# A change to a kernel

A Trainium2 kernel in Tile for eight cores. Each change is traced through the code before it is run; then its result is given, and at the end why.

## The inputs

From the reference program:

~~~python
D_MODEL = 2048
BATCH = 1
SEQ = 512
DEPTH = 1
N_META = 16
BLOCK_Q = 128
SB_HEADS = 8
SB_HEAD_DIM = 128
SB_WIDTH = SB_HEADS * SB_HEAD_DIM
DIFF_HEADS = 8
DIFF_QK_DIM = 64
DIFF_V_DIM = 2 * DIFF_QK_DIM
DIFF_QK_WIDTH = DIFF_HEADS * 2 * DIFF_QK_DIM
DIFF_WIDTH = DIFF_HEADS * DIFF_V_DIM
MIX_WIDTH = SB_WIDTH + DIFF_WIDTH
IN_SIZES = (SB_WIDTH, SB_WIDTH, SB_WIDTH, SB_WIDTH,
            DIFF_QK_WIDTH, DIFF_QK_WIDTH, DIFF_WIDTH, DIFF_WIDTH)
IN_WIDTH = 4 * SB_WIDTH + 2 * DIFF_QK_WIDTH + 2 * DIFF_WIDTH
ROPE_THETA = 500000.0
ROT_DIM = DIFF_QK_DIM // 4
RMS_EPS = 1e-6
SUBLN_EPS = 1e-5
kernel_name = "hybrid_stickbreak_diffattn_layer"
_drawn_inputs = setup_float32
def setup_float32(seed: int = 0) -> dict:
    key = jax.random.key(0)
    ks = jax.random.split(key, 13)
    f32 = jnp.float32
    x = jax.random.normal(ks[0], (BATCH, SEQ, D_MODEL), f32)
    meta = jax.random.normal(ks[1], (N_META, D_MODEL), f32)
    norm_w = 1.0 + 0.02 * jax.random.normal(ks[2], (DEPTH, D_MODEL), f32)
    w_in = jax.random.normal(ks[3], (DEPTH, D_MODEL, IN_WIDTH), f32) * D_MODEL ** -0.5
    q_norm_w = 1.0 + 0.02 * jax.random.normal(ks[4], (DEPTH, DIFF_QK_DIM), f32)
    k_norm_w = 1.0 + 0.02 * jax.random.normal(ks[5], (DEPTH, DIFF_QK_DIM), f32)
    lambda_q1 = 0.1 * jax.random.normal(ks[6], (DEPTH, DIFF_QK_DIM), f32)
    lambda_k1 = 0.1 * jax.random.normal(ks[7], (DEPTH, DIFF_QK_DIM), f32)
    lambda_q2 = 0.1 * jax.random.normal(ks[8], (DEPTH, DIFF_QK_DIM), f32)
    lambda_k2 = 0.1 * jax.random.normal(ks[9], (DEPTH, DIFF_QK_DIM), f32)
    subln_w = 1.0 + 0.02 * jax.random.normal(ks[10], (DEPTH, DIFF_V_DIM), f32)
    w_out = jax.random.normal(ks[11], (DEPTH, MIX_WIDTH, D_MODEL), f32) * MIX_WIDTH ** -0.5
    return {"x": x, "meta": meta, "norm_w": norm_w, "w_in": w_in,
            "q_norm_w": q_norm_w, "k_norm_w": k_norm_w,
            "lambda_q1": lambda_q1, "lambda_k1": lambda_k1,
            "lambda_q2": lambda_q2, "lambda_k2": lambda_k2,
            "subln_w": subln_w, "w_out": w_out}
def setup_float32(seed=0):
    import zlib
    import numpy as np
    out = dict(_drawn_inputs(seed))
    spreads = {}
    factors = {'norm_w': 3.761,
     'q_norm_w': 8.0,
     'k_norm_w': 8.0,
     'lambda_q1': 6.971,
     'lambda_k2': 8.0,
     'subln_w': 22.897}
    for name, (base, spread) in spreads.items():
        noise = np.random.default_rng([zlib.crc32(name.encode()), seed]).standard_normal(out[name].shape)
        drawn = base * np.exp(spread * noise) if base else spread * noise
        out[name] = __import__('jax').numpy.asarray(drawn.astype(out[name].dtype))
    for name, factor in factors.items():
        out[name] = (out[name] * factor).astype(out[name].dtype)
    return out
def setup_inputs():
    return {k: jnp.asarray(v).astype(jnp.bfloat16) for k, v in setup_float32(0).items()}
~~~

## The kernel

This version passes the check below.

~~~python
import math
from contextlib import ExitStack
import ml_dtypes
import numpy as np
from concourse import mybir
import concourse.bass as bass
from concourse.libnrt import PhysicalAddress, logical_to_physical_core_id, get_dma_mask_from_physical
AF = mybir.ActivationFunctionType
ALU = mybir.AluOpType
AX = mybir.AxisListType
BF = mybir.dt.bfloat16
FH = mybir.dt.float16
F32 = mybir.dt.float32
ORDER = """
D00 D01 C0 S00 S10 S20 S30 RB RB RB D10 KD DE0 D11 KD DE3 KD KS KS S21 DE1 DQ0 S01 S31 DQ0 DE2 DQ1 KD DW0 DW1 DQ0 S11 V20 SE2 DW3 SE3 DQ3 DQ3 SE1 SE0 DQ1 DW2 V10 DQ2 DQ3 DQ4 DQ1 V21 SS2 C1 KV DW4 DQ2 DQ2 SS2 DF0 VE2 C1 SS3 V00 TD0 SS3 SS1 DF3 DQ4 SS3 DF2 TD0 DF1 DQ4 TD3 SS2 V11 TD3 TD1 KV TD1 DF4 SS0 G20 SS2 SS3 SS0 SS1 TD2 Kd Kd TD2 V01 SD31 SD31 VE1 SD31 C1 G21 SS2 SS0 G30 SS3 GE2 SS0 SS1 SD30 KV VE0 SD30 G31 SS1 V30 KV SD30 W3 SD11 SD20 GE3 SD11 T30 V31 SD11 SS1 SD20 GE2 SD20 T30 SD21 GE3 VE3 T20 SD21 SD10 T31 G10 SD21 T20 T10 SD01 T31 PV3 SD10 SD10 W2 W1 T21 PV3 T21 SD01 G11 PV3 PV3 SD01 T10 SS0 T11 PV3 GE1 PV3 GE1 T11 SD00 SD00 SD00 PV2 PV3 PV3 T00 W0 PV1 PV2 PV3 PV2 G00 PV2 PV2 PV1 PV1 T00 PV1 PV1 T01 PV2 T01 PV1 G01 GE0 PV2 PV0 PV1 PV2 GE0 PV1 O30 PV2 PV0 PV0 O31 PV0 PV0 PV1 PV0 PV0 O31 O20 O21 PV0 O10 O11 O21 PV0 Y0 O00 O11 O01 O01 Y1
"""
def input_shard_spec():
    eight = ("core_a", "core_b", "hbm")
    return {"w_out": (None, None, eight), "x": (None, None, eight), "meta": (None, eight), "norm_w": (None, eight)}
def _consts():
    pos = np.arange(528, dtype=np.float64)
    inv = 500000.0 ** (-np.arange(0, 16, 2, dtype=np.float64) / 16)
    ang = pos[:, None] * inv[None, :]
    c, s = np.cos(ang), np.sin(ang)
    row = np.concatenate([c, c, -s, s], axis=1)
    tab = np.zeros((128, 5, 32), np.float32)
    for b in range(4):
        tab[:, b] = row[16 + 128 * b:16 + 128 * (b + 1)]
    tab[112:, 4] = row[:16]
    ident = np.eye(128, dtype=np.float32)
    q = np.arange(128)[:, None]
    k = np.arange(128)[None, :]
    m_sb = np.where(k < q, 0.0, 1.0).astype(np.float32)
    m_df = np.where(k <= q, 0.0, -1e30).astype(np.float32)
    cst = np.concatenate([ident, m_sb, m_df], axis=1)
    return tab.reshape(128, 160), cst.astype(ml_dtypes.bfloat16)
def kernel(tc, ins, outs):
    nc = tc.nc
    x, meta, w, wo, out = ins["x"], ins["meta"], ins["w_in"], ins["w_out"], outs[0]
    tab_np, cst_np = _consts()
    tab_d = nc.inline_tensor(tab_np)
    cst_d = nc.inline_tensor(cst_np)
    lam_init = 0.8 - 0.6 * math.exp(0.0)
    SEGS = [(4, 5), (0, 1), (2, 6), (3, 7)]
    with tc.sbuf_pool(name="sbuf", bufs=1) as pool, tc.sbuf_pool(name="work", bufs=2) as wk, \
            tc.psum_pool(name="pst", bufs=2) as pst, tc.psum_pool(name="psa", bufs=3) as psa, \
            tc.psum_pool(name="pss", bufs=1) as pss, tc.psum_pool(name="psm", bufs=1) as psm:
        pid = nc.sync.partition_id()
        xs = pool.tile([128, 4, 256], BF, name="xs")
        wt = pool.tile([128, 16, 8, 128], BF, name="wt")
        mt = pool.tile([128, 256], BF, name="mt")
        idt = pool.tile([128, 128], BF, name="idt")
        ident = idt[:]
        mk = pool.tile([128, 2, 528], BF, name="mk")
        idh = pool.tile([128, 128], FH, name="idh")
        tab = pool.tile([128, 5, 2, 16], F32, name="tab")
        nwb = pool.tile([128, 2], BF, name="nwb")
        wq = pool.tile([128, 2, 64], BF, name="wq")
        lv = pool.tile([128, 4, 64], BF, name="lv")
        sub = pool.tile([128, 1], BF, name="sub")
        subc = pool.tile([128, 1], F32, name="subc")
        Ss = [pool.tile([128, 17 + 128 * (b + 1)], F32, name=f"S{b}") for b in range(4)]
        wot = pool.tile([128, 16, 256], BF, name="wot")
        xv = x[0].rearrange("(b p) d -> p b d", p=128)
        wv = w[0].rearrange("(k p) (s c) -> p k s c", p=128, s=8)
        nc.scalar.dma_start(out=xs[:], in_=xv)
        nc.scalar.dma_start(out=ident, in_=cst_d[:, 0:128])
        nc.scalar.dma_start(out=nwb[:], in_=ins["norm_w"][0].rearrange("(j p) -> p j", p=128))
        nc.vector.memset(mt[:], 0.0)
        nc.scalar.dma_start(out=mt[112:128, :], in_=meta[:, :])
        def load_w(p, j):
            for g in SEGS[p]:
                nc.sync.dma_start(out=wt[:, j::2, g, :], in_=wv[:, j::2, g, bass.ds(pid * 128, 128)])
        def hold_w(p, j):
            for g in SEGS[p]:
                nc.gpsimd.memset(wt[0:1, j, g, 0:1], 0.0)
        mhalf = pool.tile([128, 8], F32, name="mhalf")
        half = pool.tile([128, 1], F32, name="half")
        nwT = pool.tile([128, 2], F32, name="nwT")
        xTm = pool.tile([128, 8, 32], FH, name="xTm")
        xm = [[pool.tile([128, 256], FH, name=f"xm{j}{h}") for h in range(2)] for j in range(2)]
        xmm = pool.tile([128, 2, 16], FH, name="xmm")
        xTp = [[pool.tile([128, 8, 256], FH, name=f"xTp{j}{h}") for h in range(2)] for j in range(2)]
        ssp = pool.tile([128, 5], F32, name="ssp")
        ssa = pool.tile([128, 8, 5], F32, name="ssa")
        mraw = pool.tile([128, 128], FH, name="mraw")
        mrawv = pool.tile([128, 2, 128], FH, name="mrawv")
        rrh = pool.tile([128, 5], FH, name="rrh")
        rrB = pool.tile([128, 512], F32, name="rrB")
        rrM = pool.tile([128, 16], F32, name="rrM")
        aws = [pool.tile([128, 240 + 128 * b + 16], BF, name=f"aw{b}") for b in range(4)]
        wws = [pool.tile([128, 240 + 128 * b + 16], BF, name=f"ww{b}") for b in range(4)]
        PARTS = {b: ((1, 2, 3, 4, 5, 6), (7,)) if b else ((1, 2), (3, 4, 5, 6), (7,)) for b in (3, 2, 1, 0)}
        yall = {b: [pool.tile([128, len(p), 256], BF, name=f"yall{b}{p[0]}") for p in PARTS[b]] for b in PARTS}
        ysem = {bp: 4 + i for i, bp in enumerate((b, p) for b in PARTS for p in PARTS[b])}
        qkB = [pool.tile([128, 2, 128], FH, name=f"qkB{b}") for b in range(5)]
        sbT = [[pool.tile([128, 256], FH, name=f"sbT{s}{h}") for h in range(2)] for s in range(2)]
        sbM = pool.tile([128, 16], FH, name="sbM")
        qkD = [pool.tile([128, 3, 128], FH, name=f"qkD{b}") for b in range(5)]
        raw = [pool.tile([128, 256], FH, name=f"raw{b}") for b in range(5)]
        rw = [pool.tile([128, 256], FH, name=f"rw{b}") for b in range(5)]
        wqk = pool.tile([128, 4, 64], BF, name="wqk")
        m4 = pool.tile([128, 8], F32, name="m4")
        m4e = pool.tile([128, 8], F32, name="m4e")
        vv = [pool.tile([128, 2, 128], BF, name=f"vv{b}") for b in range(5)]
        gss = [pool.tile([128, 4], F32, name=f"gss{b}") for b in range(5)]
        gse = [pool.tile([128, 4], F32, name=f"gse{b}") for b in range(5)]
        rst = [pool.tile([128, 4], F32, name=f"rst{b}") for b in range(5)]
        rr = pool.tile([128, 8], F32, name="rr")
        ms = pool.tile([128, 8], F32, name="ms")
        sst = pool.tile([128, 5], F32, name="sst")
        hr = pool.tile([128, 4], F32, name="hr")
        ls = pool.tile([128, 2], F32, name="ls")
        le = pool.tile([128, 2], F32, name="le")
        nlam = pool.tile([128, 1], F32, name="nlam")
        mps = psm.tile([128, 3, 16], F32, name="mps")
        acc1 = [psa.tile([128, 2, 256], F32, name="acc") for _ in range(2)]
        def wseg(k, p):
            a, b = SEGS[p]
            return wt[:, k, a:b + 1:(b - a), :]
        def xk(k, b):
            return xTp[k % 2][b // 2][:, k // 2, (b % 2) * 128:(b % 2 + 1) * 128]
        def xmk(k):
            return xTm[:, k // 2, (k % 2) * 16:(k % 2 + 1) * 16]
        ET = mybir.EngineType
        load_w(0, 0)
        order = ExitStack()
        order.enter_context(tc.manual_schedule(engines={ET.PE, ET.Activation, ET.DVE, ET.Pool, ET.SP}))
        warm = pool.tile([128, 512], BF, name="warm")
        nc.gpsimd.memset(warm[:], 0.0)
        wps = psa.tile([128, 512], F32, name="acc")
        def heat(n):
            for _ in range(n):
                nc.tensor.matmul(wps[:], warm[:, 0:128], warm[:], start=True, stop=True, skip_group_check=True)
        with tc.collective(replica_groups=[list(range(8))],
                           shared_outs=[t[:] for tt in xTp for t in tt] + [xTm[:], ssa[:]], sems=6) as cc:
            xsem = cc.sems
            def gather(i, dst, src):
                cc.remote_dma_broadcast_einops(dst, src, remote_sem=xsem[i], repeat="R p f -> S p R f")
                cc.wait_inc(xsem[i], 16, acquire=[dst])
            nc.scalar.preload_act_table_set("exp_and_others")
            nc.vector.tensor_copy(nwT[:], nwb[:])
            heat(4)
            for j in range(2):
                for h in range(2):
                    tp = pst.tile([128, 256], BF, name="tp")
                    for b in range(2):
                        nc.tensor.transpose(tp[:, b * 128:(b + 1) * 128], xs[:, 2 * h + b, j * 128:(j + 1) * 128], ident)
                    nc.vector.tensor_scalar_mul(xm[j][h][:], tp[:], nwT[:, j:j + 1])
            gather(0, xTp[0][0][:], xm[0][0][:])
            gather(1, xTp[0][1][:], xm[0][1][:])
            for b in range(4):
                jk = wk.tile([128, 256], BF, name="junka")
                nc.scalar.activation(jk[:], xs[:, b, :], AF.Square, accum_out=ssp[:, b:b + 1])
            jk = wk.tile([128, 256], BF, name="junka")
            nc.scalar.activation(jk[:], mt[:], AF.Square, accum_out=ssp[:, 4:5])
            tp = pst.tile([128, 2, 128], BF, name="tp")
            for j in range(2):
                nc.tensor.transpose(tp[:, j, :], mt[:, j * 128:(j + 1) * 128], ident)
            nc.vector.tensor_mul(xmm[:], tp[:, :, 112:128], nwT[:].unsqueeze(2).broadcast_to([128, 2, 16]))
            hold_w(1, 0)
            hold_w(0, 1)
            for tl in (mraw, mrawv):
                nc.gpsimd.memset(tl[:], 0.0)
            for b in range(4):
                nc.gpsimd.memset(qkD[b][0:64, 0, :], 0.0)
                nc.gpsimd.memset(qkD[b][64:128, 2, :], 0.0)
            nc.gpsimd.memset(mk[:, :, 0:400], 0.0)
            for tl in aws + wws:
                nc.gpsimd.memset(tl[:, 0:112], 0.0)
            for b in range(4):
                nc.gpsimd.memset(Ss[b][:, 16 + 128 * (b + 1):17 + 128 * (b + 1)], 1.0)
            gather(4, ssa[:], ssp[:])
            gather(5, xTm[:], xmm[:].rearrange("p j t -> p (j t)"))
            gather(2, xTp[1][0][:], xm[1][0][:])
            gather(3, xTp[1][1][:], xm[1][1][:])
            hold_w(1, 1)
            load_w(1, 0)
            load_w(0, 1)
            nc.sync.dma_start(out=wq[:, 0, :], in_=ins["q_norm_w"][0].partition_broadcast(128))
            nc.sync.dma_start(out=wq[:, 1, :], in_=ins["k_norm_w"][0].partition_broadcast(128))
            nc.sync.dma_start(out=tab[:].rearrange("p a b c -> p (a b c)"), in_=tab_d[:, :])
            load_w(1, 1)
            nc.sync.dma_start(out=mk[:, :, 400:528], in_=cst_d[:, 128:384].rearrange("p (s c) -> p s c", s=2))
            load_w(2, 0)
            for i, n in enumerate(["lambda_q1", "lambda_k1", "lambda_q2", "lambda_k2"]):
                nc.sync.dma_start(out=lv[:, i, :], in_=ins[n][0].partition_broadcast(128))
            nc.sync.dma_start(out=sub[:], in_=ins["subln_w"].rearrange("o p -> p o"))
            load_w(2, 1)
            load_w(3, 0)
            load_w(3, 1)
            nc.sync.dma_start(out=wot[:], in_=wo[0].rearrange("(t p) c -> p t c", p=128))
            for t_, v_ in ((mhalf, -0.5), (half, 0.5), (ms, 1.0)):
                nc.vector.memset(t_[:], v_)
            nc.vector.tensor_copy(idh[:], ident)
            nc.vector.tensor_reduce(sst[:], ssa[:].rearrange("p r c -> p c r"), AX.X, ALU.add)
            nc.vector.tensor_scalar(ms[:, 0:5], sst[:], 1.0 / 2048, 1e-6, ALU.mult, ALU.add)
            nc.gpsimd.tensor_tensor(rr[:, 0:5], ms[:, 0:5], mhalf[:, 0:5], ALU.pow)
            nc.vector.tensor_scalar_mul(m4[:], ms[:], 4.0 / 128)
            nc.vector.tensor_scalar_mul(m4e[:], ms[:], 4e-5)
            heat(5)
        acc = {}
        def proj(key, p, b, h):
            if h == 0:
                acc[key] = psa.tile([128, 256], F32, name="acc")
            for k in range(h, 16, 2):
                nc.tensor.matmul(acc[key][:], xk(k, b), wseg(k, p), start=(k == 0), stop=(k == 15))
        def D(j, h):
            for k in range(j, 16, 2):
                for b in (2 * h, 2 * h + 1):
                    nc.tensor.matmul(acc1[h][:, b % 2, :], xk(k, b), wseg(k, 0),
                                     start=(k == 0 and b % 2 == 0), stop=(k == 15), skip_group_check=True)
            yield
        def rope(v, b, n):
            t1 = wk.tile([128, n, 16], F32, name="t1")
            t2 = wk.tile([128, n, 2, 8], F32, name="t2")
            cb = tab[:, b, 0:1, :].broadcast_to([128, n, 16])
            sbt = tab[:, b, 1:2, :].broadcast_to([128, n, 16])
            nc.vector.tensor_mul(t1[:], v, cb)
            nc.vector.tensor_mul(t2[:], v.rearrange("p n (h e) -> p n h e", h=2)[:, :, ::-1, :],
                                 sbt.rearrange("p n (h e) -> p n h e", h=2))
            nc.vector.tensor_add(v, t1[:], t2[:].rearrange("p n h e -> p n (h e)"))
        def LO(b):
            return 0 if b < 4 else 2
        def DE(b):
            src = acc1[b // 2][:, b % 2, :]
            if b < 2:
                nc.scalar.activation(raw[b][:], src, AF.Copy, scale=rr[:, b:b + 1])
            else:
                nc.vector.tensor_scalar_mul(raw[b][:], src, rr[:, b:b + 1])
            yield
        def DQ(b):
            lo = LO(b)
            j = wk.tile([128, 256], F32, name="jg")
            nc.scalar.activation(j[:, lo * 64:], raw[b][:, lo * 64:], AF.Square)
            yield
            nc.vector.tensor_reduce(gss[b][:, lo:4], j[:, lo * 64:].rearrange("p (g d) -> p g d", d=64), AX.X, ALU.add)
            yield
            nc.gpsimd.tensor_scalar(gse[b][:, lo:4], gss[b][:, lo:4], 1.0 / 64, 1e-6, ALU.mult, ALU.add)
            nc.gpsimd.tensor_tensor(rst[b][:, lo:4], gse[b][:, lo:4], mhalf[:, lo:4], ALU.pow)
            yield
        def DW(b):
            lo = LO(b)
            nc.vector.tensor_mul(rw[b][:, lo * 64:], raw[b][:, lo * 64:],
                                 wqk[:, lo:4, :].rearrange("p g d -> p (g d)"))
            yield
        def DF(b):
            qkb = qkB[b][:].rearrange("p s (c d) -> p (s c) d", c=2)
            lo = LO(b)
            nc.vector.tensor_mul(qkb[:, lo:4, :], rw[b][:, lo * 64:].rearrange("p (g d) -> p g d", d=64),
                                 rst[b][:, lo:4].unsqueeze(2).broadcast_to([128, 4 - lo, 64]))
            rope(qkb[:, lo:4, 0:16], b, 4 - lo)
            yield
        def C0():
            nc.vector.tensor_scalar_mul(wqk[:, 0:2, :], wq[:, 0:1, :].broadcast_to([128, 2, 64]), 0.125)
            nc.vector.tensor_copy(wqk[:, 2:4, :], wq[:, 1:2, :].broadcast_to([128, 2, 64]))
            nc.vector.tensor_scalar_mul(hr[:], rr[:, 0:4], 0.5)
            yield
        def C1():
            nc.vector.tensor_scalar_mul(subc[:], sub[:], 1.0 - lam_init)
            lj = wk.tile([128, 2, 64], F32, name="lj")
            for i in range(2):
                nc.vector.scalar_tensor_tensor(lj[:, i, :], lv[:, 2 * i, :], 1.0, lv[:, 2 * i + 1, :], ALU.mult,
                                               ALU.mult, accum_out=ls[:, i:i + 1])
            yield
            nc.scalar.activation(le[:], ls[:], AF.Exp)
            yield
            nc.vector.tensor_sub(nlam[:], le[:, 1:2], le[:, 0:1])
            nc.vector.tensor_scalar_add(nlam[:], nlam[:], -lam_init)
            yield
        sacc = {}
        def RB():
            nc.vector.tensor_copy(rrh[:], rr[:, 0:5])
            yield
            tp = pst.tile([128, 512], F32, name="tp")
            for b in range(4):
                nc.tensor.matmul(tp[:, b * 128:(b + 1) * 128], rrh[:, b:b + 1].broadcast_to([128, 128]), idh[:],
                                 start=True, stop=True, skip_group_check=True)
            nc.tensor.matmul(mps[:, 2, :], rrh[:, 4:5].broadcast_to([128, 128]), idh[:, 112:128], start=True, stop=True,
                             skip_group_check=True)
            yield
            nc.scalar.copy(rrB[:], tp[:])
            nc.scalar.copy(rrM[:], mps[:, 2, :])
            yield
        def S(c, j):
            i, h = c // 2, c % 2
            if h == 0 and j == 0:
                sacc[i] = pss.tile([128, 2, 256], F32, name="sacc", offset=0) if i else \
                    psa.tile([128, 2, 256], F32, name="acc")
            for k in range(j, 16, 2):
                nc.tensor.matmul(sacc[i][:, h, :], wt[:, k, i, :], xTp[j][h][:, k // 2, :],
                                 start=(k == 0 and h == 0), stop=(k == 15), skip_group_check=True)
            yield
        def SE(c):
            i, h = c // 2, c % 2
            nc.vector.tensor_mul(sbT[i][h][:], sacc[i][:, h, :], rrB[:, h * 256:(h + 1) * 256])
            yield
        def TD(b):
            tp = pst.tile([128, 2, 128], FH, name="tp")
            for s in range(2):
                nc.tensor.transpose(tp[:, s, :], qkB[b][:, s, :], idh[:])
            yield
            nc.scalar.copy(qkD[b][:, 1, :], tp[:, 1, :])
            nc.scalar.copy(qkD[b][64:128, 0, :], tp[64:128, 0, :])
            nc.scalar.copy(qkD[b][0:64, 2, :], tp[0:64, 0, :])
            yield
        def KD():
            for k in range(16):
                nc.tensor.matmul(mps[:, 0, :], wt[:, k, 5, :], xmk(k), start=(k == 0), stop=(k == 15),
                                 skip_group_check=True)
            yield
            nc.vector.tensor_copy(mraw[:, 112:128], mps[:, 0, :])
            yield
            mnp = pst.tile([128, 128], FH, name="tp")
            nc.tensor.transpose(mnp[:], mraw[:], idh[:])
            yield
            nc.scalar.activation(raw[4][:, 128:256], mnp[:], AF.Copy, scale=rr[:, 4:5])
            yield
        def Kd():
            tp = pst.tile([128, 128], FH, name="tp")
            nc.tensor.transpose(tp[:], qkB[4][:, 1, :], idh[:])
            yield
            nc.scalar.copy(qkD[4][:, 1, 112:128], tp[:, 112:128])
            yield
        def KS():
            for k in range(16):
                nc.tensor.matmul(mps[:, 1, :], wt[:, k, 1, :], xmk(k), start=(k == 0), stop=(k == 15),
                                 skip_group_check=True)
            yield
            nc.vector.tensor_mul(sbM[:], mps[:, 1, :], rrM[:])
            yield
        def KV():
            mps2 = psm.tile([128, 3, 16], F32, name="mps")
            for s in (0, 1):
                for k in range(16):
                    nc.tensor.matmul(mps2[:, s, :], wt[:, k, SEGS[2][s], :], xmk(k), start=(k == 0),
                                     stop=(k == 15), skip_group_check=True)
            yield
            nc.vector.tensor_copy(mrawv[:, :, 112:128], mps2[:, 0:2, :])
            yield
            mnp = pst.tile([128, 2, 128], FH, name="tp")
            for s in range(2):
                nc.tensor.transpose(mnp[:, s, :], mrawv[:, s, :], idh[:])
            yield
            nc.scalar.activation(vv[0][:], mnp[:], AF.Copy, scale=rr[:, 4:5])
            yield
        def V(b, h):
            proj(("v", b), 2, b, h)
            yield
        def VE(b):
            nc.scalar.activation(vv[b + 1][:], acc[("v", b)][:].rearrange("p (s c) -> p s c", s=2), AF.Copy,
                                 scale=rr[:, b:b + 1])
            yield
        scn = [0]
        e5s, es, ss = {}, {}, {}
        def scores(b, lq, km, kf):
            n = 128 * (b + 1)
            if b == 3:
                sc = pss.tile([128, 1024], F32, name=f"scw{scn[0]}", offset=0)
                o = 496
            else:
                sc = pss.tile([128, 512], F32, name=f"sc{scn[0]}", offset=2048 * (scn[0] % 2))
                o = 0
            scn[0] += 1
            nc.tensor.matmul(sc[:, o:o + 16], lq, km, start=True, stop=(b == 3),
                             skip_group_check=True)
            for c in range(b + 1):
                nc.tensor.matmul(sc[:, o + 16 + c * 128:o + 144 + c * 128], lq, kf(c),
                                 start=(b == 3 and c == 0), stop=True, skip_group_check=True)
            return sc[:, o:o + 16 + n]
        def sbk(i, b):
            return sbT[i][b // 2][:, (b % 2) * 128:(b % 2 + 1) * 128]
        def SS(b):
            L = 16 + 128 * (b + 1)
            S_ = Ss[b]
            sc = scores(b, sbk(0, b), sbM[:], lambda c: sbk(1, c))
            yield
            t = wk.tile([128, 528], F32, name="t")
            nc.scalar.activation(t[:, 0:L], sc, AF.Tanh, scale=-0.5 / math.sqrt(128.0))
            yield
            kp = wk.tile([128, 528], F32, name="kp")
            nc.scalar.activation(kp[:, 0:L], t[:, 0:L], AF.Identity, scale=0.5, bias=half[:])
            yield
            nc.vector.tensor_tensor_scan(out=S_[:, 0:L][:, ::-1], data0=kp[:, 0:L][:, ::-1],
                                         data1=mk[:, 0, 528 - L:528][:, ::-1], initial=1.0,
                                         op0=ALU.mult, op1=ALU.max)
            yield
            nc.gpsimd.tensor_tensor(aws[b][:, 112:112 + L], S_[:, 1:L + 1], S_[:, 0:L], ALU.subtract)
            yield
        def SD(b, c):
            L = 16 + 128 * (b + 1)
            sc = scores(b, qkD[b][:, 2 - 2 * c, :], qkD[4][:, 1, 112:128], lambda i: qkD[i][:, 1, :])
            yield
            mx = wk.tile([128, 1], F32, name="mx")
            sm = wk.tile([128, 528], F32, name=f"sm{c}")
            nc.vector.tensor_tensor_reduce(sm[:, 0:L], sc, mk[:, 1, 528 - L:528], -1.0, 3e38, ALU.add, ALU.min, mx[:])
            yield
            e = es[b, c] = wk.tile([128, 528], BF, name=f"e{c}")
            s = ss[b, c] = wk.tile([128, 1], F32, name=f"s{c}")
            nc.scalar.activation(e[:, 0:L], sm[:, 0:L], AF.Exp, scale=-1.0, bias=mx[:], accum_out=s[:])
            yield
        def W(b):
            L = 16 + 128 * (b + 1)
            ri = wk.tile([128, 1], F32, name="ri")
            nc.vector.reciprocal(ri[:], ss[b, 1][:])
            cf = wk.tile([128, 1], F32, name="cf")
            nc.vector.scalar_tensor_tensor(cf[:], ss[b, 0][:], nlam[:], ri[:], ALU.mult, ALU.mult)
            e5 = e5s[b] = pool.tile([128, 1], F32, name=f"e5{b}")
            nc.vector.scalar_tensor_tensor(e5[:], ss[b, 0][:], m4e[:, b:b + 1], ss[b, 0][:], ALU.mult, ALU.mult)
            nc.vector.scalar_tensor_tensor(wws[b][:, 112:112 + L], es[b, 1][:, 0:L], cf[:], es[b, 0][:, 0:L],
                                           ALU.mult, ALU.add)
            yield
        gates = [pool.tile([128, 256], F32, name=f"gates{b}") for b in range(4)]
        mixT = [pool.tile([128, 256], BF, name=f"mixT{b}") for b in range(4)]
        mixall = [pool.tile([128, 8, 256], BF, name=f"mixall{b}") for b in range(4)]
        yb = [pool.tile([128, 256], BF, name=f"yb{b}") for b in range(4)]
        sTs, ys = {}, {}
        def G(b, h):
            proj(("g", b), 3, b, h)
            yield
        def GE(b):
            a = acc[("g", b)]
            tg = wk.tile([128, 256], F32, name="tg")
            nc.scalar.activation(tg[:], a[:], AF.Tanh, scale=hr[:, b:b + 1])
            yield
            nc.vector.scalar_tensor_tensor(gates[b][:], tg[:], 1.0, a[:], ALU.add, ALU.mult)
            yield
        def T(b, vi):
            src = (aws, wws)[vi][b]
            tp = pst.tile([128, 5, 128], BF, name="tp")
            sT = sTs[b, vi] = wk.tile([128, 5, 128], BF, name=f"sT{vi}")
            n = b + 2
            for c in range(n):
                nc.tensor.transpose(tp[:, c, :], src[:, c * 128:(c + 1) * 128], ident)
            yield
            if vi == 0:
                nc.vector.tensor_copy(sT[:, 0:n, :], tp[:, 0:n, :])
            else:
                nc.scalar.copy(sT[:, 0:n, :], tp[:, 0:n, :])
            yield
        def PV(b):
            n = b + 2
            o = psa.tile([128, 256], F32, name="acc")
            for vi in (1, 0):
                for c in range(n):
                    nc.tensor.matmul(o[:, vi * 128:(vi + 1) * 128], sTs[b, vi][:, c, :], vv[c][:, vi, :],
                                     start=(c == 0), stop=(c == n - 1))
            yield
            mix = wk.tile([128, 256], BF, name="mix")
            jo = wk.tile([128, 128], F32, name="jo")
            os_ = wk.tile([128, 1], F32, name="os")
            nc.scalar.activation(jo[:], o[:, 128:256], AF.Square, accum_out=os_[:])
            yield
            oe = wk.tile([128, 1], F32, name="oe")
            nc.vector.scalar_tensor_tensor(oe[:], os_[:], m4[:, b:b + 1], e5s[b][:], ALU.mult, ALU.add)
            yield
            ro = wk.tile([128, 1], F32, name="ro")
            nc.gpsimd.tensor_tensor(ro[:], oe[:], mhalf[:, 0:1], ALU.pow)
            yield
            nc.vector.scalar_tensor_tensor(mix[:, 0:128], o[:, 0:128], hr[:, b:b + 1], gates[b][:, 0:128],
                                           ALU.mult, ALU.mult)
            yield
            nc.vector.scalar_tensor_tensor(mix[:, 128:256], o[:, 128:256], ro[:], gates[b][:, 128:256],
                                           ALU.mult, ALU.mult)
            yield
            tp = pst.tile([128, 2, 128], BF, name="tp")
            for j in range(2):
                nc.tensor.transpose(tp[:, j, :], mix[:, j * 128:(j + 1) * 128], ident)
            yield
            nc.vector.tensor_copy(mixT[b][:, 0:128], tp[:, 0, :])
            nc.vector.tensor_scalar_mul(mixT[b][:, 128:256], tp[:, 1, :], subc[:])
            yield
            if b != 0:
                share(b)
            yield
        def share(b):
            cc.remote_dma_broadcast_einops(mixall[b][:], mixT[b][:], remote_sem=sems[b], repeat="R p f -> S p R f")
            cc.wait_inc(sems[b], 16, acquire=[mixall[b][:]])
        def Y(i):
            for arm in tc.SwitchCoreId(engines=[ET.Pool], n=128):
                rank = arm.logical % 8
                root = arm.logical - rank
                cores = [logical_to_physical_core_id(root + r, arm.node_id_4) for r in range(8)]
                pa = PhysicalAddress.from_phys(cores[0], node_id=arm.node_id_4)
                for b in ((3,), (2, 1, 0))[i]:
                    if rank == 0:
                        for p, t in zip(PARTS[b], yall[b]):
                            cc.wait_inc(sems[ysem[b, p]], sum(bin(get_dma_mask_from_physical(cores[r], cores[0])).count("1")
                                                              for r in p), acquire=[t[:]])
                    else:
                        (p, t), = [(p, t) for p, t in zip(PARTS[b], yall[b]) if rank in p]
                        cc.remote_dma(t[:, rank - p[0], :], yb[b][:], remote_sem=sems[ysem[b, p]], pid=pa.pnc,
                                      routing_id=pa.rid,
                                      dma_engine_mask=get_dma_mask_from_physical(int(arm) % 128, cores[0]))
                if i == 0:
                    share(0)
            yield
        def O(b, h):
            if h == 0:
                ys[b] = psa.tile([128, 256], F32, name="acc")
            for i in range(h * 8, h * 8 + 8):
                j, r = i // 8, i % 8
                nc.tensor.matmul(ys[b][:], mixall[b][:, r, j * 128:(j + 1) * 128], wot[:, j * 8 + r, :],
                                 start=(i == 0), stop=(i == 15))
            yield
            if h == 1:
                nc.vector.tensor_add(yb[b][:], ys[b][:], xs[:, b, :])
                nc.scalar.dma_start(out=out[0, b * 128:(b + 1) * 128, 0:256], in_=yb[b][:])
                yield
        units = {f.__name__: f for f in (D, DE, DQ, DW, DF, C0, C1, RB, S, SE, TD, KD, Kd, KS, KV, V, VE, SS, SD, W, G, GE,
                                         T, PV, O, Y)}
        live = {}
        def emit(text):
            for word in text.split():
                if word not in live:
                    name = word.rstrip("0123456789") if word not in units else word
                    live[word] = units[name](*map(int, word[len(name):]))
                next(live[word], None)
        with tc.collective(replica_groups=[list(range(8))],
                           shared_outs=[t[:] for t in sum(yall.values(), mixall)], sems=13) as cc:
            sems = cc.sems
            heat(3)
            emit(ORDER)
        order.close()
        with tc.If(pid == 0):
            for b in (3, 2, 1, 0):
                for p, t in zip(PARTS[b], yall[b]):
                    nc.sync.dma_start(out=out[0, b * 128:(b + 1) * 128, p[0] * 256:(p[-1] + 1) * 256],
                                      in_=t[:].rearrange("p r c -> p (r c)"))
~~~

## The check

Each version is built for the chip and then run in the instruction-level simulator with its race detector on. The run must end, and the outputs must be finite and agree with the reference within bounds. A version can fail by a data race, a semaphore race, a deadlock, NaN or inf, wrong values, a read of memory that it has not written, or a refusal by the build. The simulator fills memory that was never written with NaN and refuses most reads of bytes that still belong to an earlier tile. Tile gives a tile its slot at its first write; tiles of one tag take their slots in the order in which the code first writes them, while other ready work may be reordered; a deadlock over slots is found when the kernel is built.

## Change 1, to the kernel above

~~~diff
--- before.py
+++ after.py
@@ -12,7 +12,7 @@
 FH = mybir.dt.float16
 F32 = mybir.dt.float32
 ORDER = """
-D00 D01 C0 S00 S10 S20 S30 RB RB RB D10 KD DE0 D11 KD DE3 KD KS KS S21 DE1 DQ0 S01 S31 DQ0 DE2 DQ1 KD DW0 DW1 DQ0 S11 V20 SE2 DW3 SE3 DQ3 DQ3 SE1 SE0 DQ1 DW2 V10 DQ2 DQ3 DQ4 DQ1 V21 SS2 C1 KV DW4 DQ2 DQ2 SS2 DF0 VE2 C1 SS3 V00 TD0 SS3 SS1 DF3 DQ4 SS3 DF2 TD0 DF1 DQ4 TD3 SS2 V11 TD3 TD1 KV TD1 DF4 SS0 G20 SS2 SS3 SS0 SS1 TD2 Kd Kd TD2 V01 SD31 SD31 VE1 SD31 C1 G21 SS2 SS0 G30 SS3 GE2 SS0 SS1 SD30 KV VE0 SD30 G31 SS1 V30 KV SD30 W3 SD11 SD20 GE3 SD11 T30 V31 SD11 SS1 SD20 GE2 SD20 T30 SD21 GE3 VE3 T20 SD21 SD10 T31 G10 SD21 T20 T10 SD01 T31 PV3 SD10 SD10 W2 W1 T21 PV3 T21 SD01 G11 PV3 PV3 SD01 T10 SS0 T11 PV3 GE1 PV3 GE1 T11 SD00 SD00 SD00 PV2 PV3 PV3 T00 W0 PV1 PV2 PV3 PV2 G00 PV2 PV2 PV1 PV1 T00 PV1 PV1 T01 PV2 T01 PV1 G01 GE0 PV2 PV0 PV1 PV2 GE0 PV1 O30 PV2 PV0 PV0 O31 PV0 PV0 PV1 PV0 PV0 O31 O20 O21 PV0 O10 O11 O21 PV0 Y0 O00 O11 O01 O01 Y1
+D00 D01 C0 S00 S10 S20 S30 RB RB RB D10 KD DE0 D11 KD DE3 KD KS KS S21 DE1 DQ0 S01 S31 DQ0 DE2 DQ1 KD DW0 DW1 DQ0 S11 V20 SE2 DW3 SE3 DQ3 DQ3 SE1 SE0 DQ1 DW2 V10 DQ2 DQ3 DQ4 DQ1 V21 SS2 C1 KV DW4 DQ2 DQ2 SS2 DF0 VE2 C1 SS3 V00 TD0 SS3 SS1 DF3 DQ4 SS3 DF2 TD0 DF1 DQ4 TD3 SS2 V11 TD3 TD1 KV TD1 DF4 SS0 G10 G30 SS2 SS3 SS0 SS1 TD2 Kd Kd TD2 V01 SD31 G11 SD31 VE1 SD31 C1 SS2 SS0 SS3 SS0 SS1 SD30 GE1 G31 GE3 GE1 KV VE0 SD30 SS1 V30 GE3 GE1 KV SD30 W3 SD11 SD20 SD11 T30 V31 SD11 SS1 SD20 SD20 T30 SD21 VE3 T20 SD21 SD10 T31 SD21 T20 T10 SD01 T31 G00 G20 TM3 TM3 PV3 SD10 SD10 W2 W1 T21 PV3 T21 G01 G21 GE0 GE2 GE0 SD01 PV3 PV3 SD01 T10 SS0 T11 PV3 PV3 T11 SD00 SD00 SD00 TM2 TM2 PV2 GE2 GE0 PV3 PV3 T00 W0 TM1 TM1 PV1 PV2 PV3 PV2 PV2 PV2 PV1 PV1 T00 PV1 PV1 T01 PV2 T01 PV1 PV2 TM0 TM0 PV0 PV1 PV2 PV1 O30 PV2 PV0 PV0 O31 PV0 PV0 PV1 PV0 PV0 O31 O20 O21 PV0 O10 O11 O21 PV0 Y0 O00 O11 O01 O01 Y1
 """
 def input_shard_spec():
     eight = ("core_a", "core_b", "hbm")
@@ -84,12 +84,11 @@
         ssp = pool.tile([128, 5], F32, name="ssp")
         ssa = pool.tile([128, 8, 5], F32, name="ssa")
         mraw = pool.tile([128, 128], FH, name="mraw")
-        mrawv = pool.tile([128, 2, 128], FH, name="mrawv")
+        mrawv = pool.tile([128, 2, 2, 16], FH, name="mrawv")
         rrh = pool.tile([128, 5], FH, name="rrh")
         rrB = pool.tile([128, 512], F32, name="rrB")
         rrM = pool.tile([128, 16], F32, name="rrM")
-        aws = [pool.tile([128, 240 + 128 * b + 16], BF, name=f"aw{b}") for b in range(4)]
-        wws = [pool.tile([128, 240 + 128 * b + 16], BF, name=f"ww{b}") for b in range(4)]
+        aw = [pool.tile([128, 2, 16 + 128 * (b + 1)], BF, name=f"aw{b}") for b in range(4)]
         PARTS = {b: ((1, 2, 3, 4, 5, 6), (7,)) if b else ((1, 2), (3, 4, 5, 6), (7,)) for b in (3, 2, 1, 0)}
         yall = {b: [pool.tile([128, len(p), 256], BF, name=f"yall{b}{p[0]}") for p in PARTS[b]] for b in PARTS}
         ysem = {bp: 4 + i for i, bp in enumerate((b, p) for b in PARTS for p in PARTS[b])}
@@ -102,7 +101,8 @@
         wqk = pool.tile([128, 4, 64], BF, name="wqk")
         m4 = pool.tile([128, 8], F32, name="m4")
         m4e = pool.tile([128, 8], F32, name="m4e")
-        vv = [pool.tile([128, 2, 128], BF, name=f"vv{b}") for b in range(5)]
+        vv = [pool.tile([128, 2, 128], BF, name=f"vv{b}") for b in range(4)]
+        vm = pool.tile([32, 2, 128], BF, name="vm")
         gss = [pool.tile([128, 4], F32, name=f"gss{b}") for b in range(5)]
         gse = [pool.tile([128, 4], F32, name=f"gse{b}") for b in range(5)]
         rst = [pool.tile([128, 4], F32, name=f"rst{b}") for b in range(5)]
@@ -166,8 +166,6 @@
                 nc.gpsimd.memset(qkD[b][0:64, 0, :], 0.0)
                 nc.gpsimd.memset(qkD[b][64:128, 2, :], 0.0)
             nc.gpsimd.memset(mk[:, :, 0:400], 0.0)
-            for tl in aws + wws:
-                nc.gpsimd.memset(tl[:, 0:112], 0.0)
             for b in range(4):
                 nc.gpsimd.memset(Ss[b][:, 16 + 128 * (b + 1):17 + 128 * (b + 1)], 1.0)
             gather(4, ssa[:], ssp[:])
@@ -336,19 +334,20 @@
                     nc.tensor.matmul(mps2[:, s, :], wt[:, k, SEGS[2][s], :], xmk(k), start=(k == 0),
                                      stop=(k == 15), skip_group_check=True)
             yield
-            nc.vector.tensor_copy(mrawv[:, :, 112:128], mps2[:, 0:2, :])
-            yield
-            mnp = pst.tile([128, 2, 128], FH, name="tp")
-            for s in range(2):
-                nc.tensor.transpose(mnp[:, s, :], mrawv[:, s, :], idh[:])
-            yield
-            nc.scalar.activation(vv[0][:], mnp[:], AF.Copy, scale=rr[:, 4:5])
+            for i in (0, 1):
+                nc.vector.tensor_mul(mrawv[:, i, i, :], mps2[:, i, :], rrM[:])
+            yield
+            mnp = pst.tile([32, 2, 128], FH, name="tp")
+            for i in range(2):
+                nc.tensor.transpose(mnp[:, i, :], mrawv[:, i].rearrange("p s t -> p (s t)"), idh[:])
+            yield
+            nc.scalar.copy(vm[:], mnp[:])
             yield
         def V(b, h):
             proj(("v", b), 2, b, h)
             yield
         def VE(b):
-            nc.scalar.activation(vv[b + 1][:], acc[("v", b)][:].rearrange("p (s c) -> p s c", s=2), AF.Copy,
+            nc.scalar.activation(vv[b][:], acc[("v", b)][:].rearrange("p (s c) -> p s c", s=2), AF.Copy,
                                  scale=rr[:, b:b + 1])
             yield
         scn = [0]
@@ -385,7 +384,7 @@
                                          data1=mk[:, 0, 528 - L:528][:, ::-1], initial=1.0,
                                          op0=ALU.mult, op1=ALU.max)
             yield
-            nc.gpsimd.tensor_tensor(aws[b][:, 112:112 + L], S_[:, 1:L + 1], S_[:, 0:L], ALU.subtract)
+            nc.gpsimd.tensor_tensor(aw[b][:, 0, :], S_[:, 1:L + 1], S_[:, 0:L], ALU.subtract)
             yield
         def SD(b, c):
             L = 16 + 128 * (b + 1)
@@ -407,46 +406,76 @@
             nc.vector.scalar_tensor_tensor(cf[:], ss[b, 0][:], nlam[:], ri[:], ALU.mult, ALU.mult)
             e5 = e5s[b] = pool.tile([128, 1], F32, name=f"e5{b}")
             nc.vector.scalar_tensor_tensor(e5[:], ss[b, 0][:], m4e[:, b:b + 1], ss[b, 0][:], ALU.mult, ALU.mult)
-            nc.vector.scalar_tensor_tensor(wws[b][:, 112:112 + L], es[b, 1][:, 0:L], cf[:], es[b, 0][:, 0:L],
+            nc.vector.scalar_tensor_tensor(aw[b][:, 1, :], es[b, 1][:, 0:L], cf[:], es[b, 0][:, 0:L],
                                            ALU.mult, ALU.add)
             yield
-        gates = [pool.tile([128, 256], F32, name=f"gates{b}") for b in range(4)]
+        gates = [pool.tile([128, 256], F32, name=f"gates{i}") for i in range(4)]
         mixT = [pool.tile([128, 256], BF, name=f"mixT{b}") for b in range(4)]
         mixall = [pool.tile([128, 8, 256], BF, name=f"mixall{b}") for b in range(4)]
         yb = [pool.tile([128, 256], BF, name=f"yb{b}") for b in range(4)]
-        sTs, ys = {}, {}
-        def G(b, h):
-            proj(("g", b), 3, b, h)
-            yield
-        def GE(b):
-            a = acc[("g", b)]
+        sTs, sTm, ys = {}, {}, {}
+        def G(i, j):
+            h = i % 2
+            if j == 0:
+                acc["g", i] = psa.tile([128, 256], F32, name="acc")
+            a = acc["g", i]
+            for k in range(j, 16, 2):
+                if i < 2:
+                    nc.tensor.matmul(a[:], wt[:, k, 3, :], xTp[j][h][:, k // 2, :], start=(k == 0), stop=(k == 15))
+                else:
+                    for b in range(2):
+                        nc.tensor.matmul(a[:, b * 128:(b + 1) * 128], xk(k, 2 * h + b), wt[:, k, 7, :],
+                                         start=(k == 0 and b == 0), stop=(k == 15), skip_group_check=True)
+            yield
+        def GE(i):
+            h = i % 2
+            a = acc["g", i]
             tg = wk.tile([128, 256], F32, name="tg")
-            nc.scalar.activation(tg[:], a[:], AF.Tanh, scale=hr[:, b:b + 1])
-            yield
-            nc.vector.scalar_tensor_tensor(gates[b][:], tg[:], 1.0, a[:], ALU.add, ALU.mult)
+            if i < 2:
+                gp = wk.tile([128, 256], F32, name="gp")
+                nc.vector.tensor_mul(gp[:], a[:], rrB[:, h * 256:(h + 1) * 256])
+                yield
+                nc.scalar.activation(tg[:], gp[:], AF.Tanh, scale=0.5)
+                a = gp
+            else:
+                for b in range(2):
+                    cols = slice(b * 128, (b + 1) * 128)
+                    nc.scalar.activation(tg[:, cols], a[:, cols], AF.Tanh, scale=hr[:, 2 * h + b:2 * h + b + 1])
+            yield
+            nc.vector.scalar_tensor_tensor(gates[i][:], tg[:], 1.0, a[:], ALU.add, ALU.mult)
             yield
         def T(b, vi):
-            src = (aws, wws)[vi][b]
-            tp = pst.tile([128, 5, 128], BF, name="tp")
-            sT = sTs[b, vi] = wk.tile([128, 5, 128], BF, name=f"sT{vi}")
-            n = b + 2
+            tp = pst.tile([128, 4, 128], BF, name="tp")
+            sT = sTs[b, vi] = wk.tile([128, 4, 128], BF, name=f"sT{vi}")
+            n = b + 1
             for c in range(n):
-                nc.tensor.transpose(tp[:, c, :], src[:, c * 128:(c + 1) * 128], ident)
+                nc.tensor.transpose(tp[:, c, :], aw[b][:, vi, 16 + c * 128:144 + c * 128], ident)
             yield
             if vi == 0:
                 nc.vector.tensor_copy(sT[:, 0:n, :], tp[:, 0:n, :])
             else:
                 nc.scalar.copy(sT[:, 0:n, :], tp[:, 0:n, :])
             yield
+        def TM(b):
+            tp = pst.tile([32, 128], BF, name="tp")
+            sT = sTm[b] = wk.tile([32, 128], BF, name="sTm")
+            nc.tensor.transpose(tp[:], aw[b][:, :, 0:16], ident)
+            yield
+            nc.scalar.copy(sT[:], tp[:])
+            yield
         def PV(b):
-            n = b + 2
+            n = b + 1
             o = psa.tile([128, 256], F32, name="acc")
-            for vi in (1, 0):
-                for c in range(n):
-                    nc.tensor.matmul(o[:, vi * 128:(vi + 1) * 128], sTs[b, vi][:, c, :], vv[c][:, vi, :],
-                                     start=(c == 0), stop=(c == n - 1))
-            yield
-            mix = wk.tile([128, 256], BF, name="mix")
+            for c in range(n):
+                nc.tensor.matmul(o[:, 128:256], sTs[b, 1][:, c, :], vv[c][:, 1, :], start=(c == 0), stop=False,
+                                 skip_group_check=True)
+            nc.tensor.matmul(o[:, 128:256], sTm[b][:], vm[:, 1, :], start=False, stop=True, skip_group_check=True)
+            for c in range(n):
+                nc.tensor.matmul(o[:, 0:128], vv[c][:, 0, :], sTs[b, 0][:, c, :], start=False, stop=False,
+                                 skip_group_check=True)
+            nc.tensor.matmul(o[:, 0:128], vm[:, 0, :], sTm[b][:], start=False, stop=True, skip_group_check=True)
+            yield
+            mix = wk.tile([128, 128], BF, name="mix")
             jo = wk.tile([128, 128], F32, name="jo")
             os_ = wk.tile([128, 1], F32, name="os")
             nc.scalar.activation(jo[:], o[:, 128:256], AF.Square, accum_out=os_[:])
@@ -457,18 +486,15 @@
             ro = wk.tile([128, 1], F32, name="ro")
             nc.gpsimd.tensor_tensor(ro[:], oe[:], mhalf[:, 0:1], ALU.pow)
             yield
-            nc.vector.scalar_tensor_tensor(mix[:, 0:128], o[:, 0:128], hr[:, b:b + 1], gates[b][:, 0:128],
-                                           ALU.mult, ALU.mult)
-            yield
-            nc.vector.scalar_tensor_tensor(mix[:, 128:256], o[:, 128:256], ro[:], gates[b][:, 128:256],
-                                           ALU.mult, ALU.mult)
-            yield
-            tp = pst.tile([128, 2, 128], BF, name="tp")
-            for j in range(2):
-                nc.tensor.transpose(tp[:, j, :], mix[:, j * 128:(j + 1) * 128], ident)
-            yield
-            nc.vector.tensor_copy(mixT[b][:, 0:128], tp[:, 0, :])
-            nc.vector.tensor_scalar_mul(mixT[b][:, 128:256], tp[:, 1, :], subc[:])
+            h, cols = b // 2, slice(b % 2 * 128, b % 2 * 128 + 128)
+            nc.vector.scalar_tensor_tensor(mixT[b][:, 0:128], o[:, 0:128], 0.5, gates[h][:, cols], ALU.mult, ALU.mult)
+            yield
+            nc.vector.scalar_tensor_tensor(mix[:], o[:, 128:256], ro[:], gates[2 + h][:, cols], ALU.mult, ALU.mult)
+            yield
+            tp = pst.tile([128, 128], BF, name="tp")
+            nc.tensor.transpose(tp[:], mix[:], ident)
+            yield
+            nc.vector.tensor_scalar_mul(mixT[b][:, 128:256], tp[:], subc[:])
             yield
             if b != 0:
                 share(b)
@@ -508,7 +534,7 @@
                 nc.scalar.dma_start(out=out[0, b * 128:(b + 1) * 128, 0:256], in_=yb[b][:])
                 yield
         units = {f.__name__: f for f in (D, DE, DQ, DW, DF, C0, C1, RB, S, SE, TD, KD, Kd, KS, KV, V, VE, SS, SD, W, G, GE,
-                                         T, PV, O, Y)}
+                                         T, TM, PV, O, Y)}
         live = {}
         def emit(text):
             for word in text.split():
~~~

### Trace

1. Diff hunks in order.
 - `ORDER`: G words now mean (i, j), GE has three stages for i < 2, TM words are added, and G and GE words move. This touches `psa` tag "acc" (3 slots), `pst` tag "tp" (2 slots) and the orders of PE, ScalarE and VectorE.
 - `mrawv` becomes [128, 2, 2, 16]; `aws`/`wws` become `aw[b]` [128, 2, L]; `vv` has 4 tiles; `vm` [32, 2, 128] is new; the zero padding memsets go.
 - KV scales by `rrM` and transposes to [32, 2, 128]; VE writes `vv[b]`.
 - SS and W write `aw[b]` planes 0 and 1.
 - G/GE: i < 2 is the transposed stick-breaking gate, i >= 2 the diff gate for two blocks.
 - T has n = b + 1; TM is new; PV accumulates both halves in one bank with one `start=True`, and stick-breaking leaves it already transposed.
 - `units` gains TM.

2. KV. `nc.vector.tensor_mul(mrawv[:, i, i, :], mps2[:, i, :], rrM[:])` fills the diagonal 16 columns. The kept loop `for tl in (mraw, mrawv): nc.gpsimd.memset(tl[:], 0.0)` zeroes the rest. There is one PSUM input and one SBUF input. `rrM` comes from the third RB, long before KV. After the transpose, rows 0-15 of `vm[:, 0]` hold stick-breaking values and rows 16-31 zero; `vm[:, 1]` is the reverse. Every byte of `vm` is written.

3. `aw`. For b = 0, L = 144; for b = 3, L = 528. SS writes all L of plane 0 and W all L of plane 1. T reads 16 + c*128 to 144 + c*128, at most 528. TM reads `aw[b][:, :, 0:16]`, 2 x 16 = 32 columns, into [32, 128]. The removed memsets served only the padding, which no read now touches. Whether the builder's `transpose` accepts a three-dimensional input against a two-dimensional output is not decided by the printed lines.

4. PV's bank. Does `start=False` on `o[:, 0:128]` add to stale data? The first matmul, c = 0, is `start=True` on `o[:, 128:256]` over 128 partitions. The Trainium skill's PSUM page says this clears the bits of the whole 2 KiB bank over the written quadrants. Columns 0:128 therefore overwrite first and add afterwards, and n >= 1 always gives that first matmul. Orientation: `vv[c][:, 0, :]` as lhsT and `sTs[b, 0]` as rhs give [v, q], matching a G(0/1) gate of [column, token].

5. Gate arithmetic. Stick-breaking: `gp` = a*rr, tanh(0.5 gp), (tanh+1)*gp, times 0.5 in PV, equals g*sigmoid(g). Before, `hr` = 0.5 rr carried the same factors. Diff keeps scale `hr` and the ro path. Token columns `h*256` and `cols` agree for b = 0..3. The values close.

6. Slots of "acc": `psa` has bufs=3. Are there ever four tiles live? Running the words by hand:
 - `wps` ends at `heat(3)`. D00 and D01 take `acc1`, S00 takes `sacc[0]`: 3 live.
 - DE0, DE3, DE1, DE2 finish `acc1`. V20 opens V2. SE1 and SE0 finish `sacc[0]`. V10 opens V1: V2, V1.
 - VE2 ends V2, then V00 opens V0: V1, V0.
 - V11 only completes V1's matmuls; its reader VE1 has not been emitted.
 - "DF4 SS0 G10 G30": G10 runs `acc["g", 1] = psa.tile(...)`: V1, V0, G1, 3 live. G30 runs the same line for i = 3: a fourth tile.

7. Can a slot be free at G30's first matmul?
 - V0 still needs V01 on PE, emitted after G30, then VE0.
 - G1 needs G11 on PE, after G30, then GE1.
 - V1 needs only VE1 on ScalarE, so that is the one candidate. The words after G30 are "SS2 SS3 SS0 SS1 TD2 Kd Kd TD2 V01 SD31 G11 SD31 VE1".

8. Could VE1 run on ScalarE while PE waits at G30? `tc.manual_schedule(engines={ET.PE, ET.Activation, ...})` names both engines, so both follow emission order. Before VE1, ScalarE has the second Kd, `nc.scalar.copy(qkD[4][:, 1, 112:128], tp[:, 112:128])`. It reads a `tp` filled by the first Kd's `nc.tensor.transpose`, which stands on PE behind G30. The second TD2 likewise copies what its first stage transposes behind G30. The Trainium skill's TensorE page says only LDWEIGHTS is pulled ahead and matmuls stay in program order, and ScalarE is strict FIFO.

9. The cycle: G30's matmul waits for V1's slot; the slot waits for VE1; VE1 stands behind the Kd copy; the Kd copy waits for the Kd transpose; that transpose stands behind G30. The former order had only G20 beside V1 and V0, and issued G30 after VE1, so three slots sufficed there.

10. Rest of the order.
 - After VE1: V0, G1, G3. GE1's first stage is the last read of G1, and VE0 ends V0 before V30.
 - G00 and G20 follow VE3; PV3 makes three.
 - GE0's first stage frees G0 before PV2 opens: PV3, G2, PV2. GE2's second word and PV3's sixth stage free two before PV1.
 - These stay at three or fewer, so G30 is the single overflow.
 - `tp` around TM3: the second T31 precedes it, leaving T10 and TM3, two of two.

11. Weighing. The arithmetic, coverage and PSUM bit state close. The three-dimensional transpose input stays an open but lesser doubt about the build. The overflow at G30 depends on no timing: four accumulators are live over three slots and the only releasable one lies behind work that depends on PE passing G30. The forecast is a deadlock over slots, found when the kernel is built.

Verdict before the run: it deadlocks (chance of passing: 5 in 100).

### Result

The version was refused by the build.

~~~text
AssertionError: matmul: the stationary operand (lhsT) lowers to [[1056, 128], [528, 2], [1, 16]], which must be a [K, M] pattern with exactly one free dimension (got 3 dims including the partition dim); slice or rearrange lhsT so its free dims merge (the compiler back end: "RHS AP can only have one free dimension")
~~~

## Trying a fix

The refused operand is `aw[b][:, :, 0:16]` in TM. In `[[1056, 128], [528, 2], [1, 16]]`, 528 is L for b = 3 and 1056 the row of two planes. A step of 528 with 16 columns taken cannot merge, so `lhsT` has 3 dims including the partition dim. The change set this off through its `aw` layout and TM's slice; step 3 left the question open. TM needs its 32 columns to merge into one free dimension. Separate transposes would put the second output at partition 16, so a VectorE copy into a small tile serves better. The input in KV is `mrawv[:, i]`, whose free dims are dense and merge; T slices one plane. Steps 6 to 9 also hold: G30 opens a fourth "acc" tile over three slots, with VE1 behind it. `G30` therefore moves just behind VE1.

~~~diff
--- before.py
+++ after.py
@@ -13,5 +13,5 @@
 F32 = mybir.dt.float32
 ORDER = """
-D00 D01 C0 S00 S10 S20 S30 RB RB RB D10 KD DE0 D11 KD DE3 KD KS KS S21 DE1 DQ0 S01 S31 DQ0 DE2 DQ1 KD DW0 DW1 DQ0 S11 V20 SE2 DW3 SE3 DQ3 DQ3 SE1 SE0 DQ1 DW2 V10 DQ2 DQ3 DQ4 DQ1 V21 SS2 C1 KV DW4 DQ2 DQ2 SS2 DF0 VE2 C1 SS3 V00 TD0 SS3 SS1 DF3 DQ4 SS3 DF2 TD0 DF1 DQ4 TD3 SS2 V11 TD3 TD1 KV TD1 DF4 SS0 G10 G30 SS2 SS3 SS0 SS1 TD2 Kd Kd TD2 V01 SD31 G11 SD31 VE1 SD31 C1 SS2 SS0 SS3 SS0 SS1 SD30 GE1 G31 GE3 GE1 KV VE0 SD30 SS1 V30 GE3 GE1 KV SD30 W3 SD11 SD20 SD11 T30 V31 SD11 SS1 SD20 SD20 T30 SD21 VE3 T20 SD21 SD10 T31 SD21 T20 T10 SD01 T31 G00 G20 TM3 TM3 PV3 SD10 SD10 W2 W1 T21 PV3 T21 G01 G21 GE0 GE2 GE0 SD01 PV3 PV3 SD01 T10 SS0 T11 PV3 PV3 T11 SD00 SD00 SD00 TM2 TM2 PV2 GE2 GE0 PV3 PV3 T00 W0 TM1 TM1 PV1 PV2 PV3 PV2 PV2 PV2 PV1 PV1 T00 PV1 PV1 T01 PV2 T01 PV1 PV2 TM0 TM0 PV0 PV1 PV2 PV1 O30 PV2 PV0 PV0 O31 PV0 PV0 PV1 PV0 PV0 O31 O20 O21 PV0 O10 O11 O21 PV0 Y0 O00 O11 O01 O01 Y1
+D00 D01 C0 S00 S10 S20 S30 RB RB RB D10 KD DE0 D11 KD DE3 KD KS KS S21 DE1 DQ0 S01 S31 DQ0 DE2 DQ1 KD DW0 DW1 DQ0 S11 V20 SE2 DW3 SE3 DQ3 DQ3 SE1 SE0 DQ1 DW2 V10 DQ2 DQ3 DQ4 DQ1 V21 SS2 C1 KV DW4 DQ2 DQ2 SS2 DF0 VE2 C1 SS3 V00 TD0 SS3 SS1 DF3 DQ4 SS3 DF2 TD0 DF1 DQ4 TD3 SS2 V11 TD3 TD1 KV TD1 DF4 SS0 G10 SS2 SS3 SS0 SS1 TD2 Kd Kd TD2 V01 SD31 G11 SD31 VE1 G30 SD31 C1 SS2 SS0 SS3 SS0 SS1 SD30 GE1 G31 GE3 GE1 KV VE0 SD30 SS1 V30 GE3 GE1 KV SD30 W3 SD11 SD20 SD11 T30 V31 SD11 SS1 SD20 SD20 T30 SD21 VE3 T20 SD21 SD10 T31 SD21 T20 T10 SD01 T31 G00 G20 TM3 TM3 PV3 SD10 SD10 W2 W1 T21 PV3 T21 G01 G21 GE0 GE2 GE0 SD01 PV3 PV3 SD01 T10 SS0 T11 PV3 PV3 T11 SD00 SD00 SD00 TM2 TM2 PV2 GE2 GE0 PV3 PV3 T00 W0 TM1 TM1 PV1 PV2 PV3 PV2 PV2 PV2 PV1 PV1 T00 PV1 PV1 T01 PV2 T01 PV1 PV2 TM0 TM0 PV0 PV1 PV2 PV1 O30 PV2 PV0 PV0 O31 PV0 PV0 PV1 PV0 PV0 O31 O20 O21 PV0 O10 O11 O21 PV0 Y0 O00 O11 O01 O01 Y1
 """
 def input_shard_spec():
@@ -460,5 +460,7 @@
             tp = pst.tile([32, 128], BF, name="tp")
             sT = sTm[b] = wk.tile([32, 128], BF, name="sTm")
-            nc.tensor.transpose(tp[:], aw[b][:, :, 0:16], ident)
+            am = wk.tile([128, 2, 16], BF, name="am")
+            nc.vector.tensor_copy(am[:], aw[b][:, :, 0:16])
+            nc.tensor.transpose(tp[:], am[:].rearrange("p s t -> p (s t)"), ident)
             yield
             nc.scalar.copy(sT[:], tp[:])
~~~

The dense `am` gives TM a stationary operand with one free dimension of 32. With G30 behind VE1, the live "acc" tiles there are V0, G1 and G3, three of three, and V30 still opens after VE0. Every TM word follows the fifth SS word and the W word of its block, so the added copy closes no cycle. `am` costs little SBUF. The remaining risk is another build rule or an unseen slot cycle in the new order. Chance of passing: 80 in 100.

The patched version passed the check.

The run confirms the two edits together; neither was run alone, so the move of `G30` is not proven necessary by a run, and the patched version was not run on a chip. The patch cures both faults for the check. It gives up the direct transpose from `aw`, adds one more VectorE copy, and gives up G30's place right behind G10. Writing the two groups of meta columns next to each other in SS and W would be another place.

## Why change 1 failed

The build's rule decides, and the message is its source: a transpose's data is the stationary operand, and its free dimensions must merge into exactly one. Before the change, every transpose in T and KV sliced one contiguous run.

The second fault rests on the slot rule: a tile of a tag can be first written only once a slot is free, and, where `tc.manual_schedule` fixes the engines' orders, work that frees one must not depend on what the waiting engine does next. The old order had G20 alone beside V1 and V0.

On a chip. The build refuses this version, so no program exists and nothing reaches a chip.

The trace in hindsight. Step 3 met the right line, computed "2 x 16 = 32 columns", and left the operand undecided as "not decided by the printed lines". It framed the question as a three-dimensional input against a two-dimensional output and did not form the strides. KV in the same diff merges its transpose input with `.rearrange("p s t -> p (s t)")`, which TM's slice does not allow. Step 11 then ranked this as a "lesser doubt" below a schedule fault, although the build ended on the operand.

The overflow of steps 6 to 9 was never reached in a run. Its recount holds, and the patched version removes it in the same try, so no run shows it by itself. Step 10 has one false count: it lists PV3 as live when PV2 opens, but the sixth PV3 word, the last to read that accumulator, stands before the first PV2 word in `ORDER`, so only G2 and PV2 are live there. The bound of three still holds.

To carry over. When a change makes a transpose or matmul take its stationary operand from a slice of a tile with several free dimensions, write out the steps and check that they merge into one. Do this before weighing any scheduling fault, because the builder can refuse the operand first.
